# A change to a kernel

A Trainium2 kernel in raw Bass. Each change is traced through the code before it is run; then its result is given, and at the end why.

## The inputs

From the reference program:

~~~python
D_MODEL = 1024
BATCH = 1
SEQ = 256
DEPTH = 2
MEM_LEN = 256
N_BRANCHES = 4
MIX_WIDTH = D_MODEL // N_BRANCHES
HEAD_DIM = 64
MIX_HEADS = MIX_WIDTH // HEAD_DIM
NSA_CMP_LEN = 32
NSA_CMP_STRIDE = 16
NSA_SLC_LEN = 64
NSA_TOP_N = 8
NSA_WINDOW = 512
Q_BLOCK = 128
FORCE_BONUS = 1e4
N_BUCKETS = 32
MAX_DISTANCE = 128
RET_CHUNK = 128
ROPE_BASE = 10000.0
RET_NORM_EPS = 1e-5
RWKV_DECAY_LORA = 32
RWKV_AAA_LORA = 32
RWKV_GATE_LORA = 64
RWKV_GN_EPS = 64e-5
RWKV_SIZES = (MIX_WIDTH, MIX_WIDTH, MIX_WIDTH, RWKV_DECAY_LORA, RWKV_AAA_LORA, RWKV_GATE_LORA)
RWKV_COLS = sum(RWKV_SIZES)
CONV_WIDTH = 3
XA_HEADS = 4
XA_HEAD_DIM = D_MODEL // XA_HEADS
D_FF = 4 * D_MODEL
IN_SIZES = (MIX_WIDTH, 6 * HEAD_DIM, 3 * MIX_HEADS, 4 * MIX_WIDTH, RWKV_COLS, 3 * MIX_WIDTH, N_BRANCHES * D_MODEL)
IN_COLS = sum(IN_SIZES)
RMS_EPS = 1e-6
NEG_INF = -1e30
DEPTH_2 = 1
D_MIX = D_MODEL
SB_HEAD_DIM = 64
D_SB = D_MIX // 2
SB_HEADS = D_SB // SB_HEAD_DIM
BLOCK_Q = 128
LRU_BLOCKS = 4
def setup_inputs(seed=0):
    out = dict(first_inputs(seed))
    for name, value in second_inputs(seed + 1).items():
        if name != "x":
            out[name + "_2"] = value
    return out
def setup_inputs(seed=0):
    import zlib
    import numpy as np
    out = dict(_drawn_inputs(seed))
    spreads = {}
    factors = {'nsa_cmp_pe': 4.692,
     'ret_norm_g': 5.121,
     'rwkv_w2': 3.081,
     'rwkv_a0': 2.768,
     'rwkv_k_k': 5.525,
     'rwkv_k_a': 4.495,
     'rwkv_ln_g': 5.468,
     'rwkv_ln_b': 5.367,
     'ln_xa_pre': 2.763,
     'ln_xa_post': 2.814,
     'ln_mlp_pre': 2.766,
     'ln_mlp_post': 2.922,
     'q_norm_g_2': 8.0,
     'k_norm_g_2': 6.375,
     'lru_conv_b_2': 6.573,
     'lru_wa_2': 2.692,
     'lru_ba_2': 22.869,
     'lru_bx_2': 8.0,
     'conf_dw_b_2': 5.305,
     'conf_ln_g_2': 4.628,
     'conf_ln_b_2': 64.0,
     'conf_pw_b_2': 6.47,
     'norm2_g_2': 4.125}
    for name, (base, spread) in spreads.items():
        noise = np.random.default_rng([zlib.crc32(name.encode()), seed]).standard_normal(out[name].shape)
        drawn = base * np.exp(spread * noise) if base else spread * noise
        out[name] = jnp.asarray(drawn.astype(out[name].dtype))
    for name, factor in factors.items():
        out[name] = (out[name] * factor).astype(out[name].dtype)
    return out
~~~

## The kernel

This version passes the check below. Parts that the changes do not touch are left out, as marked.

~~~python
import math
from contextlib import ExitStack
import numpy as np
import concourse.bass as bass
from concourse import mybir
F32 = mybir.dt.float32
FR = mybir.dt.float32r
ALU = mybir.AluOpType
ACT = mybir.ActivationFunctionType
AX = mybir.AxisListType
MUL, ADD, SUB, MAX = ALU.mult, ALU.add, ALU.subtract, ALU.max
RING = 5
UNIT = 2048
ARENA = 17600
NEG = -1e30
LOOK = 2
MORE = 3
CAP = 64
class Cols:
    def __init__(self, items):
        self.at, self.n = {}, 0
        for name, n in items:
            self.at[name] = (self.n, n)
            self.n += n
SHAPE_COLS = Cols([("ident", 128), ("rev", 128), ("rot", 128), ("bones", 128), ("ones", 128),
                   ("tri_ge", 128), ("iota", 64), ("s_lt_t", 128), ("s_le_t", 128), ("bdiag", 128),
                   ("lev", 7 * 128), ("rowf", 2), ("eps6", 1), ("eps5", 1), ("eps64", 1)])
ONCE_COLS = Cols([("causal", 384), ("onehot", 512), ("dec", 4 * 384), ("cos", 256), ("sin", 256)])
LAYER_ITEMS = [("g_mix", 8), ("g_xa", 8), ("g_mem", 8), ("g_mlp", 8), ("pe", 32), ("ret_g", 2),
               ("mu", 7), ("w0", 2), ("a0", 2), ("k_k", 2), ("k_a", 2), ("r_k", 2), ("ln_g", 2),
               ("ln_b", 2), ("lora", 256), ("conv", 6)]
PAR_COLS = Cols([(f"{n}{l}", c) for l in range(2) for n, c in LAYER_ITEMS]
                + [("rel", 4)])
PAR2_COLS = Cols([("g1", 8), ("g2n", 8), ("qg", 1), ("kg", 1), ("cw", 8), ("cb", 2),
                   ("wa", 256), ("wx", 256), ("ba", 2), ("bx", 2), ("lam", 2), ("dw", 62), ("db", 2),
                   ("lng", 2), ("lnb", 2), ("pw", 512), ("pb", 2), ("og", 8), ("rt", 288)])
def shape_constants():
    c = np.zeros((128, SHAPE_COLS.n), np.float32)
    once = np.zeros((128, ONCE_COLS.n), np.float32)
    def put(name, a):
        arr, cols = (c, SHAPE_COLS) if name in SHAPE_COLS.at else (once, ONCE_COLS)
        o, n = cols.at[name]
        arr[:a.shape[0], o:o + n] = a
    p = np.arange(128)
    eye = np.eye(128, dtype=np.float32)
    put("ident", eye)
    put("rev", eye[::-1])
    rot = np.zeros((128, 128), np.float32)
    for m in range(128):
        d = m % 64
        if d < 32:
            rot[m + 32, m] = -1.0
        else:
            rot[m - 32, m] = 1.0
    put("rot", rot)
    blk = (p[:, None] // 64 == p[None, :] // 64).astype(np.float32)
    put("bones", blk)
    put("bdiag", blk)
    put("ones", np.ones((128, 128), np.float32))
    put("tri_ge", (p[:, None] >= p[None, :]).astype(np.float32))
    put("iota", np.tile(np.arange(CAP, dtype=np.float32), (128, 1)))
    put("s_lt_t", (p[:, None] < p[None, :]).astype(np.float32))
    put("s_le_t", (p[:, None] <= p[None, :]).astype(np.float32))
    half = 32
    inv = (np.float32(10000.0) ** (-np.arange(half, dtype=np.float32) / np.float32(half))).astype(np.float32)
    ang = np.arange(256, dtype=np.float32)[:, None] * inv[None, :]
    put("cos", np.cos(ang).astype(np.float32).T[p % 32])
    put("sin", np.sin(ang).astype(np.float32).T[p % 32])
    m = np.arange(384)
    put("causal", np.where(m[None, :] > 128 + p[:, None], np.float32(NEG), np.float32(0)))
    lev = np.zeros((128, 7, 128), np.float32)
    for i in range(7):
        s = 1 << i
        a, b = p[:, None], p[None, :]
        lev[:, i, :] = (a // (2 * s) == b // (2 * s)) & (a % (2 * s) < s) & (b % (2 * s) >= s)
    put("lev", lev.reshape(128, -1))
    dist = np.maximum(255 - np.arange(512), 0)
    nf = np.maximum(dist, 1).astype(np.float32)
    large = 16 + (np.log(nf / np.float32(16)) / np.float32(math.log(8.0)) * np.float32(16)).astype(np.int32)
    bucket = np.where(dist < 16, dist, np.minimum(large, 31))
    put("onehot", (np.arange(32)[:, None] == bucket[None, :]).astype(np.float32))
    put("rowf", np.stack([(p >= 31), np.ones(128)], 1).astype(np.float32))
    dec = np.zeros((128, 4, 384), np.float64)
    for h in range(4):
        lg = math.log(1.0 - 2.0 ** (-5.0 - h))
        for c0, (s0, t0, n) in ((0, (0, 0, 256)), (256, (128, 128, 128))):
            d = (t0 + np.arange(n))[None, :] - (s0 + p)[:, None]
            dec[:, h, c0:c0 + n] = np.where(d >= 0, np.exp(np.maximum(d, 0) * lg) * 0.125, 0.0)
    put("dec", dec.reshape(128, -1).astype(np.float32))
    for nm, v in (("eps6", 1e-6), ("eps5", 1e-5), ("eps64", 64e-5)):
        put(nm, np.full((128, 1), v, np.float32))
# ... lines 92 to 107 left out
def pieces():
    big, wide, half = [(8, 256)] * 2, [(4, 512)] * 2, [(2, 1024)] * 2
    out = []
    for _ in range(2):
        out += [big, [(8, 128), (8, 140)], big, big, big, [(8, 256), (8, 128)], big, [(8, 256)]]
        out += [big] * 8 + [half] * 2 + [big] * 10 + [big] + ([big, wide] * 7) + [wide]
    out += [big] * 7
    out += [big] * 2 + [big, big, wide] * 31 + [wide]
    return out
class Stream:
    def __init__(self, key):
        self.key, self.n, self.ops = key, 0, []
    def put(self, fn, deps, inc=True):
        self.ops.append((tuple(d for d in deps if d is not None), fn, inc))
        if inc:
            self.n += 1
        return (self.key, self.n)
    def now(self):
        return (self.key, self.n) if self.n else None
    def play(self, eng, sems, flag, flag_token):
        seen = {}
        self.run(eng, sems, self.ops, seen)
        eng.wait_ge(sems[flag_token[0]], flag_token[1])
        v = eng.value_load(flag, min_val=0, max_val=1)
        with eng.If(v == 0):
            self.run(eng, sems, self.paths[0], dict(seen))
        with eng.Else():
            self.run(eng, sems, self.paths[1], dict(seen))
    def run(self, eng, sems, ops, seen):
        for deps, fn, inc in ops:
            need = {}
            for k, v in deps:
                need[k] = max(need.get(k, 0), v)
            for k, v in need.items():
                if seen.get(k, 0) < v:
                    eng.wait_ge(sems[k], v)
                    seen[k] = v
            if fn is None:
# ... lines 146 to 149 left out
def build(nc, W, CW, CS, CO, PR, PR2, GB, x_in, mem_in, out, scratch, bias_d, gate_d, dbg):
    ctx = ExitStack()
    with ctx:
        def sb(name, n):
            return ctx.enter_context(nc.sbuf_tensor(name, [128, n], F32))
# ... lines 155 to 157 left out
        X = sb("resid", 2048)
        hl = ctx.enter_context(nc.sbuf_tensor("hl", [128, 3 * 4096], FR))
        ht = ctx.enter_context(nc.sbuf_tensor("ht", [128, 4096], FR))
        ax = ctx.enter_context(nc.sbuf_tensor("ax", [128, 4096], FR))
        arena = sb("arena", ARENA)
        psum = ctx.enter_context(nc.psum_tensor("psum", [128, 8, 512], F32))
        P, A, V, G, S, D = (Stream(k) for k in "PAVGSD")
        sems = {k: ctx.enter_context(nc.semaphore(f"s_{k}")) for k in "PAVGSD"}
        dma_n = {}
        def dma(stream, key, dst, src, deps=()):
            if key not in sems:
                sems[key] = ctx.enter_context(nc.semaphore(f"s_{key}"))
                dma_n[key] = 0
            dma_n[key] = dma_n.get(key, 0) + 16
            sem = sems[key]
            stream.put(lambda e: e.dma_start(dst, src).then_inc(sem, 16), deps, inc=False)
            return (key, dma_n[key])
        def C(name):
            o, n = SHAPE_COLS.at[name]
            return cst[:, o:o + n]
        def R(name):
            if name in PAR_COLS.at:
                o, n = PAR_COLS.at[name]
                return par[:, o:o + n]
            o, n = PAR2_COLS.at[name]
            return par2[0][:, o:o + n]
        par2 = [None]
        def vt(o, a, b, op, *deps):
            return V.put(lambda e: e.tensor_tensor(o, a, b, op), (V.now(), *deps))
        def vs(o, a, s1, s2, op0, op1, *deps):
            if s2 is None:
                return V.put(lambda e: e.tensor_scalar(o, a, s1, None, op0), (V.now(), *deps))
            return V.put(lambda e: e.tensor_scalar(o, a, s1, s2, op0, op1), (V.now(), *deps))
        def vst(o, a, s, b, op0, op1, *deps):
            return V.put(lambda e: e.scalar_tensor_tensor(out=o, in0=a, scalar=s, in1=b, op0=op0, op1=op1),
                         (V.now(), *deps))
        def vc(o, a, *deps):
            return V.put(lambda e: e.tensor_copy(o, a), (V.now(), *deps))
        def vr(o, a, op, *deps):
            return V.put(lambda e: e.tensor_reduce(o, a, AX.X, op), (V.now(), *deps))
        def vrec(o, a, *deps):
            return V.put(lambda e: e.reciprocal(o, a), (V.now(), *deps))
        def vset(o, v, *deps):
            return V.put(lambda e: e.memset(o, v), (V.now(), *deps))
        def act(o, a, f, *deps, bias=0.0, scale=1.0, acc=None):
            if acc is None:
                return A.put(lambda e: e.activation(o, a, f, bias=bias, scale=scale), (A.now(), *deps))
            return A.put(lambda e: e.activation(o, a, f, bias=bias, scale=scale, accum_out=acc), (A.now(), *deps))
        def ac(o, a, *deps):
            return A.put(lambda e: e.activation(o, a, ACT.Copy), (A.now(), *deps))
        def mm(o, pairs, *deps, start=True, stop=True, skip=False):
            n = len(pairs)
            for i, (a, b) in enumerate(pairs):
                tok = P.put(lambda e, a=a, b=b, i=i: e.matmul(o, a, b, start=start and i == 0,
                                                              stop=stop and i == n - 1, skip_group_check=skip),
                            deps if i == 0 else (), inc=i == n - 1)
            return tok
        def tr(o, a, *deps):
            return P.put(lambda e: e.transpose(o, a, C("ident")), deps)
        free = [(i, None) for i in range(8)]
        def bank():
            return free.pop(0)
        def give(b, tok):
            free.append((b, tok))
# ... lines 222 to 224 left out
        def fetch(n, slot, *deps):
            u = wr["fetched"]
            if u >= len(units):
                return
            k, w = units[u]
            dst = slot[:, 0:k * w]
            src = bass.AP(tensor=W.tensor, offset=wr["o"], ap=[[k * w, 128], [1, k * w]])
            landed[u] = (n, slot, dma(S, f"w{n}", dst, src, deps))
            wr["fetched"], wr["o"] = u + 1, wr["o"] + 128 * k * w
        def split():
            u = wr["split"]
            wr["split"] = u + 1
            n_, slot, t = landed[u]
            k, w = units[u]
            n, s = k * w, u % 3
            raw = slot[:, 0:n]
            hi, lo = hl[:, 4096 * s:4096 * s + n], hl[:, 4096 * s + 2048:4096 * s + 2048 + n]
            a = ac(hi, raw, t, hl_free[s])
            v = vt(lo, raw, hi.bitcast(F32), SUB, a, t)
            ready[u] = (hi.rearrange("p (k n) -> p k n", k=k), lo.rearrange("p (k n) -> p k n", k=k), v)
            fetch(n_, slot, a, v)
        def unit():
            u = wr["unit"]
            while wr["split"] <= min(u + LOOK, len(units) - 1):
                split()
            return ready[u]
        def done(tok):
            hl_free[wr["unit"] % 3] = tok
            wr["unit"] += 1
        def mm3(o, ops, *deps, start=True, stop=True):
            pairs = []
            for (ah, al_), (bh, bl) in ops:
                pairs += [(ah, bh), (ah, bl), (al_, bh)]
            return mm(o, pairs, *deps, start=start, stop=stop)
        def cut(dst, src, *deps):
            a = ac(dst[0], src, *deps)
            return vt(dst[1], src, dst[0].bitcast(F32), SUB, a)
        ar = {"n": 0}
        def al(*dims):
            n = int(np.prod(dims))
            o = ar["n"]
            ar["n"] += n
            ar["m"] = max(ar.get("m", 0), ar["n"])
            v = arena[:, o:o + n]
            if len(dims) == 2:
                v = v.rearrange("p (a b) -> p a b", a=dims[0])
            if len(dims) == 3:
                v = v.rearrange("p (a b c) -> p a b c", a=dims[0], b=dims[1])
            return v
        def again(ap, c):
            dims = "p a b -> p (a b)"
            return ap.rearrange(dims)[:, 512 * c:512 * c + 512].rearrange("p (h n) -> p h n", h=4)
        def barrier(*more):
            toks = [q.now() for q in (P, A, V, G)] + list(more)
            for q in (A, V, D):
                q.put(None, toks, inc=False)
            ar["n"] = 0
        def dump(name, ap):
            if name in dbg:
                t = dma(D, "dbg", dbg[name], ap, [q.now() for q in (P, A, V, G)])
                for q in (P, A, V, G):
                    q.put(None, (t,), inc=False)
# ... lines 287 to 290 left out
        def pair8(t):
            return tuple(t[:, 2048 * i:2048 * i + 2048].rearrange("p (k t) -> p k t", k=8) for i in range(2))
# ... lines 293 to 295 left out
        for q in (P, A, V, G):
            q.put(None, (t_cst, t_par, t_x, t_once), inc=False)
        def rsq(o, a, scale, eps, *deps):
            t = act(o, a, ACT.Sqrt, *deps, bias=C(eps), scale=scale)
            return vrec(o, o, t)
        def norm_T(src, dst, gname, junk, rs, xn, full=None):
            for t in range(2):
                a = act(junk, src[:, t, :], ACT.Square, V.now(), acc=rs[:, t:t + 1])
            rsq(rs[:, 2:4], rs[:, 0:2], 1.0 / 1024, "eps6")
            if full is None:
                full = al(8, 256)
            for t in range(2):
                v = vs(xn[:, t, :], src[:, t, :], rs[:, 2 + t:3 + t], None, MUL, None)
                for j in range(2):
                    b, r = bank()
                    for k in range(4):
                        p = tr(psum[:, b, 128 * k:128 * k + 128], xn[:, t, 512 * j + 128 * k:512 * j + 128 * k + 128],
                               *((v, r) if k == 0 else ()))
                    pv = psum[:, b, :].rearrange("p (k n) -> p k n", k=4)
                    sl = (slice(None), slice(4 * j, 4 * j + 4), slice(128 * t, 128 * t + 128))
                    v2 = vt(full[sl], pv, R(gname)[:, 4 * j:4 * j + 4].unsqueeze(2).broadcast_to([128, 4, 128]), MUL, p)
                    give(b, v2)
                    last = cut((dst[0][sl], dst[1][sl]), full[sl], v2)
            return last
        def post_add(banks, gb, tgb, toks, rs, tmp):
            for t in range(2):
                for j in range(2):
# ... lines 323 to 333 left out
        def tok_out(lhs, *deps):
            banks, toks = [[bank() for _ in range(2)] for _ in range(2)], [[None] * 2 for _ in range(2)]
            for q in range(4):
                wh, wl, tw = unit()
                j, c = q // 2, 256 * (q % 2)
                for t in range(2):
                    b, r = banks[t][j]
                    ts = slice(128 * t, 128 * t + 128)
                    toks[t][j] = mm3(psum[:, b, c:c + 256], [((lhs[0][:, k, ts], lhs[1][:, k, ts]), (wh[:, k, :], wl[:, k, :]))
                                                             for k in range(8)], r, tw, *deps)
                done(toks[1][j])
            return [[b for b, _ in row] for row in banks], toks
        def proj(rhs, *deps):
            wh, wl, tw = unit()
            b, r = bank()
            for q in range(wh.shape[2] // 128):
                cs = slice(128 * q, 128 * q + 128)
                tok = mm3(psum[:, b, 256 * q:256 * q + 256],
                          [((wh[:, k, cs], wl[:, k, cs]), (rhs[0][:, k, :], rhs[1][:, k, :])) for k in range(8)],
                          r, tw, *deps)
            done(tok)
            return b, tok
        def proj_rows(rhs, *deps):
            wh, wl, tw = unit()
            b, r = bank()
            w = wh.shape[2]
            for t in range(2):
                ts = slice(128 * t, 128 * t + 128)
                tok = mm3(psum[:, b, 256 * t:256 * t + w],
                          [((rhs[0][:, k, ts], rhs[1][:, k, ts]), (wh[:, k, :], wl[:, k, :])) for k in range(8)],
                          r, tw, *deps)
            done(tok)
            return b, tok
        def kview(w, k=8):
            return w.rearrange("p (k n) -> p k n", k=k)
        def half(b, q=None):
            v = psum[:, b, :].rearrange("p (q n) -> p q n", q=2)
            return v if q is None else v[:, q, :]
        def head_stats(src, eps, scale, sqb, rb, *deps):
            v = vt(sqb, src, src, MUL, *deps)
            b, r = bank()
            p = mm(psum[:, b, :], [(C("bones"), sqb.rearrange("p a b -> p (a b)"))], v, r)
            a = act(rb, half(b), ACT.Sqrt, p, V.now(), bias=C(eps), scale=scale)
            give(b, a)
            return vrec(rb, rb, a)
        def head_norm(o, eps, cen, sqb, rb, *deps):
            b, r = bank()
            p = mm(psum[:, b, :], [(C("bones"), o.rearrange("p a b -> p (a b)"))], r, *deps)
            v = vst(cen, half(b), -1.0 / 64, o, MUL, ADD, p)
            give(b, v)
            head_stats(cen, eps, 1.0 / 64, sqb, rb)
            return vt(cen, cen, rb, MUL)
        def gpost(l, i):
            gbt = al(1024)
            return gbt, dma(D, "gb", gbt, GB[l * 3 + i:l * 3 + i + 1, :].broadcast_to([128, 1024]))
        for n in range(RING):
            fetch(n, ring[:, UNIT * n:UNIT * n + UNIT])
        rowb = al(512)
        b, r = bank()
        p = mm(psum[0:4, b, :], [(R("rel")[0:32, :], onehot[0:32, :])], r)
        a = ac(rowb[0:4, :], psum[0:4, b, :], p)
        give(b, a)
        t1 = dma(D, "hk", scratch, rowb[0:4, :], (a,))
        hank = al(4, 384)
        t2 = dma(D, "hk", hank, bass.AP(tensor=scratch.tensor, offset=0, ap=[[1, 128], [512, 4], [1, 384]]), (t1,))
        bm = al(4, 384)
        for h in range(4):
# ... lines 401 to 403 left out
            give(b, v)
        t_bias = dma(D, "hk", bias_d, bm, (v,))
        t_gl = []
        for l in range(2):
            barrier(t_bias)
            oT = [tuple(ax[:, 1024 * m + 512 * i:1024 * m + 512 * i + 512].rearrange("p (j n) -> p j n", j=2)
                        for i in range(2)) for m in range(4)]
            base = 0
            junk, rs, xn = al(1024), al(8), al(2, 1024)
            th = norm_T(Xv, hTv, f"g_mix{l}", junk, rs, xn)
            barrier()
            zr = al(7, 257)
# ... lines 416 to 423 left out
            def f_raw(i):
                b, tok = proj(hTv)
                got["raw", i] = ac(raw[:, i:i + 2, :], half(b), tok)
                give(b, got["raw", i])
            def f_g():
                b, tok = proj(hTv)
                a = act(gth, half(b), ACT.Tanh, tok, scale=0.5)
                v = vst(gs, gth, 1.0, half(b), ADD, MUL, a)
                give(b, v)
            def f_v():
                b, tok = proj_rows(hTv)
                got["rv"] = ac(rv, half(b), tok)
                give(b, got["rv"])
            def f_zr(i):
                b, tok = proj(hTv)
                m = min(2, 7 - i)
                got["zr"] = ac(zr[:, i:i + m, 1:257], half(b)[:, 0:m, :], tok)
                give(b, got["zr"])
            def f_bc(i):
                b, tok = proj(hTv)
                got["bc"] = ac(bc[:, i:i + 2, :], half(b), tok)
                give(b, got["bc"])
            def f_u():
                b, tok = proj(hTv)
                v = vt(u[:, :, 2:258], half(b), bc[:, 2:4, :], MUL, tok, got["bc"])
                give(b, v)
            def f_gate(g):
                b, tok = proj(hTv)
                a = act(stg[g % 2], half(b), ACT.Tanh, tok, sent.get(g - 2), scale=0.5)
                give(b, a)
                sent[g] = dma(D, f"g{g % 2}", gate_d[:, 512 * g:512 * g + 512],
                              stg[g % 2].rearrange("p a b -> p (a b)"), (a, *t_gl))
            todo += [(f_raw, 0), (f_raw, 2), (f_g,), (f_v,)] + [(f_zr, i) for i in (0, 2, 4, 6)]
            todo += [(f_bc, 0), (f_bc, 2), (f_u,)] + [(f_gate, g) for g in range(16)]
            def fill(n, keep=0):
                while n and len(todo) > keep:
                    f_, *arg = todo.pop(0)
                    f_(*arg)
                    n -= 1
# ... lines 463 to 500 left out
            VB = al(4, 64)
# ... lines 502 to 739 left out
            M = {}
# ... lines 741 to 797 left out
            for c in range(2):
# ... lines 799 to 828 left out
                a2 = ac(yT[:, :, cs], psum[:, b, 0:256].rearrange("p (a n) -> p a n", a=2), tok)
                give(b, a2)
                if c == 0:
                    b, r = bank()
                    for j in range(2):
                        js = slice(128 * j, 128 * j + 128)
                        tok = mm(psum[:, b, js], [(tm["b"][:, c, js], Ub[:, js]), (tm["k"][:, c, js], tm["v"][:, c, js])],
                                 r, a)
                    for j in range(2):
                        v = vst(Ms[:, j, :], psum[:, b, 128 * j:128 * j + 128], midv[:, j, c, 4:5], C("bdiag"),
                                MUL, MUL, tok)
                    give(b, v)
            head_norm(yT, "eps64", t1_, t2_, Ep.rearrange("p (a c) b -> p a (c b)", a=2), a2)
            for j in range(2):
                vs(t1_[:, j, :], t1_[:, j, :], R(f"ln_g{l}")[:, j:j + 1], R(f"ln_b{l}")[:, j:j + 1], MUL, ADD)
            vt(t1_, t1_, bon, ADD)
            v = vt(t1_, t1_, gg, MUL)
            toT[2] = cut(oT[2], t1_, v)
            fill(19)
            barrier()
# ... lines 849 to 855 left out
            v = vt(xt, xt, bc[:, 0:2, :], MUL)
            toT[3] = cut(oT[3], xt, v)
            Gt = al(32, 256)
            for m in range(4):
                got["gl", m] = dma(D, f"gl{m}", Gt[:, 8 * m:8 * m + 8, :].rearrange("p a b -> p (a b)"),
                                      gate_d[:, 2048 * m:2048 * m + 2048], (sent[14], sent[15]))
            t_gl = [got["gl", m] for m in range(4)]
# ... lines 863 to 954 left out
            def up(g):
                for i in (0, 2):
                    b, tok = proj(hTv, th)
                    a = act(rl, half(b), ACT.Relu, tok, V.now())
                    give(b, a)
                    v = vt(sq, rl, rl, MUL, a)
                    v = cut(tuple(x[:, i:i + 2, :] for x in hh[g % 2]), sq, v, tokd[g % 2])
                return v
            def down(g, v):
                for j in range(2):
                    wh, wl, tw = unit()
                    for t in range(2):
                        ts = slice(128 * t, 128 * t + 128)
                        b, r = acc[t][j]
                        tok = mm3(psum[:, b, :], [((hh[g % 2][0][:, k, ts], hh[g % 2][1][:, k, ts]),
                                                   (wh[:, k, :], wl[:, k, :])) for k in range(4)],
                                  r, tw, v, start=g == 0, stop=g == 7)
                        tl[t][j] = tok
                    done(tok)
                tokd[g % 2] = tok
# ... lines 975 to 995 left out
        junk, rs, xn = al(1024), al(8), al(2, 1024)
        th = norm_T(Xv, hTv, "g1", junk, rs, xn)
# ... lines 998 to 1154 left out
        for i, n in enumerate((4, 2, 2)):
            v = vt(sqa[:, 0:n, :], yc[i], yc[i], MUL)
            b, r = bank()
            p = mm(psum[:, b, 0:256], [(C("ones"), sqa[:, j, :]) for j in range(n)], r, v)
            a = act(t2[:, 0, :], psum[:, b, 0:256], ACT.Sqrt, p, bias=C("eps6"), scale=1.0 / (128 * n))
            give(b, a)
            vrec(t2[:, 0, :], t2[:, 0, :], a)
            vt(yc[i], yc[i], t2[:, 0:1, :].broadcast_to([128, n, 256]), MUL)
            for j in range(n):
                q = (0, 4, 6)[i] + j
                v = vs(yc[i][:, j, :], yc[i][:, j, :], R("og")[:, q:q + 1], None, MUL, None)
            q = (0, 4, 6)[i]
            v = cut(tuple(x[:, q:q + n, :] for x in axv), yc[i], v)
        banks, toks = tok_out(axv, v)
        for t in range(2):
            for j in range(2):
                xs = Xv[:, t, 512 * j:512 * j + 512]
                v = vt(xs, xs, psum[:, banks[t][j], :], ADD, toks[t][j])
                give(banks[t][j], v)
        dump("x_mid", X[:, :])
        barrier()
        al(PAR2_COLS.n)
        for n in range(MORE):
            fetch(RING + n, al(UNIT), *[q.now() for q in (P, A, V)])
        junk, rs, xn, hf = al(1024), al(8), al(2, 1024), al(8, 256)
        th = norm_T(Xv, hTv, "g2n", junk, rs, xn, hf)
        lg, oh, l3, s4, gw = al(2, 36), al(2, 4), al(2, 32), al(2, 16), al(2, 32)
        oh1, mk_, posm, flg = al(2, 32), al(2, 32), al(2, 32), al(4)
        rt = R("rt").rearrange("p (k n) -> p k n", k=8)
        b, r = bank()
        for t in range(2):
            tok = mm(psum[:, b, 64 * t:64 * t + 36], [(hf[:, k, 128 * t:128 * t + 128], rt[:, k, :]) for k in range(8)],
                     r, th)
        a = ac(lg, psum[:, b, 0:128].rearrange("p (t n) -> p t n", t=2)[:, :, 0:36], tok)
        give(b, a)
        def col(i):
            return s4[:, :, i:i + 1]
        vr(col(0), lg[:, :, 0:4], MAX, a)
        vt(oh, lg[:, :, 0:4], col(0).broadcast_to([128, 2, 4]), ALU.is_equal)
        v = vt(lg[:, :, 0:4], lg[:, :, 0:4], col(0).broadcast_to([128, 2, 4]), SUB)
        a = act(lg[:, :, 0:4], lg[:, :, 0:4], ACT.Exp, v)
        vr(col(1), lg[:, :, 0:4], ADD, a)
        vrec(col(1), col(1))
        vs(oh, oh, -1.0, 1e30, ADD, MUL)
        for t in range(2):
            vt(l3[:, t, :].rearrange("p (g e) -> p g e", g=4), lg[:, t, 4:36].rearrange("p (g e) -> p g e", g=4),
               oh[:, t, :].unsqueeze(2).broadcast_to([128, 4, 8]), ADD)
        vr(col(2), l3, MAX)
        vt(oh1, l3, col(2).broadcast_to([128, 2, 32]), ALU.is_equal)
        vst(l3, oh1, -2e30, l3, MUL, ADD)
        vr(col(3), l3, MAX)
        vt(gw, l3, col(3).broadcast_to([128, 2, 32]), ALU.is_equal)
        v = vt(col(4), col(3), col(2), SUB)
        a = act(col(4), col(4), ACT.Exp, v)
# ... lines 1209 to 1220 left out
        tok = mm(psum[:, b, 64:96], [(C("ones"), mk_[:, 0, :]), (C("ones"), mk_[:, 1, :])])
# ... lines 1222 to 1244 left out
        def finish(tok, after):
            for q in (P, A, V, G):
                q.put(None, (tok,) if q is A else (), inc=False)
            t_out = dma(A, "out", out.rearrange("b (t p) d -> p (b t) d", t=2), Xv, (tok,))
            A.put(None, (t_out,), inc=False)
            D.put(None, [(k, dma_n[k]) for k in ("hk", "gb", "dec", "bm", "cw", "mem", "p2", "cs", "g0", "g1", "gl0", "gl1", "gl2", "gl3", "dbg") if k in dma_n], inc=False)
            assert wr["unit"] == len(units), (wr["unit"], len(units))
            for q in (P, A, V, G, S, D):
                q.paths.append(q.ops)
        for q in (P, A, V, G, S, D):
            q.paths = []
        begin()
        acc = [[bank() for _ in range(2)] for _ in range(2)]
        tacc = [[None] * 2 for _ in range(2)]
        OH = [al(2, 128) for _ in range(2)]
        OG = [al(2, 128) for _ in range(2)]
        XF = junk.rearrange("p (k n) -> p k n", k=8)
        XE = [tuple(ax[:, 2048 * g + 1024 * i:2048 * g + 1024 * i + 1024].rearrange("p (k t) -> p k t", k=8)
                    for i in range(2)) for g in range(2)]
        aT = [tuple(ht[:, 512 * g + 256 * i:512 * g + 256 * i + 256].rearrange("p (k t) -> p k t", k=4)
                    for i in range(2)) for g in range(2)]
        sgm = al(512)
        YE = [hf.rearrange("p k t -> p (k t)")[:, 1024 * i:1024 * i + 1024] for i in range(2)]
        SE = [al(2, 128) for _ in range(2)]
        tx, ty, t_read, t_at = {}, {}, {}, {}
        def gather(p):
            i = p % 2
            for t in range(2):
                for e in range(2):
                    x_ = posm[:, t, 2 * p + e:2 * p + e + 1]
                    v = vs(OH[i][:, t, CAP * e:CAP * e + CAP], C("iota"), x_, None, ALU.is_equal, None,
                           t_read.get(("oh", p - 2)))
                    g = gw[:, t, 2 * p + e:2 * p + e + 1]
                    vg_ = vs(OG[i][:, t, CAP * e:CAP * e + CAP], OH[i][:, t, CAP * e:CAP * e + CAP], g, None, MUL, None,
                             t_read.get(("og", p - 2)))
            for j in range(2):
                b, r = bank()
                for k in range(4):
                    c = 512 * j + 128 * k
                    tok = mm(psum[:, b, 128 * k:128 * k + 128], [(xn[:, t, c:c + 128], OH[i][:, t, :]) for t in range(2)],
                             r, v)
                js = slice(4 * j, 4 * j + 4)
                v2 = vt(XF[:, js, :], psum[:, b, :].rearrange("p (k n) -> p k n", k=4),
                        R("g2n")[:, js].unsqueeze(2).broadcast_to([128, 4, 128]), MUL, tok)
                give(b, v2)
                v2 = cut(tuple(x[:, js, :] for x in XE[i]), XF[:, js, :], v2, t_read.get(("x", p - 2)))
            t_read["oh", p] = tok
            tx[p] = v2
            b, r = bank()
            for t in range(2):
                tok = tr(psum[:, b, 128 * t:128 * t + 128], OG[i][:, t, :], r, vg_)
            t_read["og", p] = tok
            a = ac(SE[i], psum[:, b, 0:256].rearrange("p (t n) -> p t n", t=2), tok, t_read.get(("s", p - 2)))
            give(b, a)
            t_at["s", p] = a
        def gate_up(e):
            p, i = e // 2, e % 2
            bs = []
            for q in range(2):
                b, r = bank()
                for c in range(2):
                    wh, wl, tw = unit()
                    tok = mm3(psum[0:CAP, b, 256 * c:256 * c + 256],
                              [(tuple(x[:, k, CAP * i:CAP * i + CAP] for x in XE[p % 2]), (wh[:, k, :], wl[:, k, :]))
                               for k in range(8)], r, tw, tx[p])
                    done(tok)
                bs.append((b, tok))
            t_read["x", p] = tok
            a = act(sgm[0:CAP, :], psum[0:CAP, bs[0][0], :], ACT.Tanh, bs[0][1], V.now(), P.now(), scale=0.5)
            v = vst(sgm[0:CAP, :], sgm[0:CAP, :], 1.0, psum[0:CAP, bs[0][0], :], ADD, MUL, a)
            give(bs[0][0], v)
            v = vt(sgm[0:CAP, :], sgm[0:CAP, :], psum[0:CAP, bs[1][0], :], MUL, tok)
            give(bs[1][0], v)
            t_at["g", e] = v
        def turn(e):
            i = e % 2
            b, r = bank()
            for k in range(4):
                tok = P.put(lambda eng, k=k: eng.transpose(psum[:, b, CAP * k:CAP * k + CAP],
                                                           sgm[0:CAP, 128 * k:128 * k + 128], C("ident")[0:CAP, 0:CAP]),
                            (r, t_at["g", e]))
            v = cut(aT[i], psum[:, b, 0:4 * CAP].rearrange("p (k n) -> p k n", k=4), tok, t_read.get(("a", e - 2)))
            give(b, v)
            t_at["a", e] = v
        def down_(e):
            p, i = e // 2, e % 2
            for j in range(2):
                wh, wl, tw = unit()
                b, r = bank()
                tok = mm3(psum[0:CAP, b, :], [(tuple(x[:, k, :] for x in aT[i]), (wh[:, k, :], wl[:, k, :]))
                                              for k in range(4)], r, tw, t_at["a", e])
                done(tok)
                a = ac(YE[p % 2][CAP * i:CAP * i + CAP, 512 * j:512 * j + 512], psum[0:CAP, b, :], tok,
                       t_read.get(("s", p - 2)))
                give(b, a)
            t_read["a", e] = tok
            t_at["y", p] = a
        def scatter(p):
            i = p % 2
            for j in range(2):
                for t in range(2):
                    b, r = acc[t][j]
                    tok = mm(psum[:, b, :], [(SE[i][:, t, :], YE[i][:, 512 * j:512 * j + 512])], r, t_at["y", p], t_at["s", p],
                             start=p == 0, stop=p == 15)
                    tacc[t][j] = tok
            t_read["s", p] = tok
        gather(0)
        gate_up(0)
        for e in range(32):
            turn(e)
            if e < 31:
                gate_up(e + 1)
            if e % 2 == 0 and e:
                scatter(e // 2 - 1)
            if e % 2 == 0 and e < 30:
                gather(e // 2 + 1)
            down_(e)
        scatter(15)
        for t in range(2):
            for j in range(2):
                xs = Xv[:, t, 512 * j:512 * j + 512]
                v = vt(xs, xs, psum[:, acc[t][j][0], :], ADD, tacc[t][j])
        finish(v, None)
        begin()
        th_ = [tuple(ax[:, 2048 * g + 1024 * i:2048 * g + 1024 * i + 1024].rearrange("p (k t) -> p k t", k=4)
                     for i in range(2)) for g in range(2)]
        sg = al(4, 256)
        tokd = [None, None]
        def expert_in(e):
            for i in (0, 2):
                b1, tok = proj(hTv)
                s_ = sg[:, i:i + 2, :]
                a = act(s_, half(b1), ACT.Tanh, tok, V.now(), scale=0.5)
                v = vst(s_, s_, 1.0, half(b1), ADD, MUL, a)
                give(b1, v)
            for i in (0, 2):
                b2, tok = proj(hTv)
                s_ = sg[:, i:i + 2, :]
                v = vt(s_, s_, half(b2), MUL, tok)
                give(b2, v)
# ... lines 1385 to 1410 left out
        @block.sync
        def _(eng):
            S.play(eng, sems, flag[0:1, :], t_flag)
        @block.gpsimd
        def _(eng):
            D.play(eng, sems, flag[0:1, :], t_flag)
        @block.scalar
        def _(eng):
            A.play(eng, sems, flag[0:1, :], t_flag)
        @block.tensor
        def _(eng):
            P.play(eng, sems, flag[0:1, :], t_flag)
        @block.vector
        def _(eng):
            V.play(eng, sems, flag[0:1, :], t_flag)
def tiles(v, n):
    return np.asarray(v).reshape(n, 128).T
def pack_params(i):
    c1 = np.zeros((128, PAR_COLS.n), np.float32)
    c2 = np.zeros((128, PAR2_COLS.n), np.float32)
    def put(name, a, r0=0):
        c, cols = (c1, PAR_COLS) if name in PAR_COLS.at else (c2, PAR2_COLS)
        o, n = cols.at[name]
        a = np.asarray(a)
        c[r0:r0 + a.shape[0], o:o + n] = a.reshape(a.shape[0], -1)
    for l in range(2):
        for nm, src in (("g_mix", "ln_mix_pre"), ("g_xa", "ln_xa_pre"), ("g_mem", "ln_mem"), ("g_mlp", "ln_mlp_pre")):
            put(f"{nm}{l}", tiles(i[src][l], 8))
        pe = i["nsa_cmp_pe"][l].T
        put(f"pe{l}", np.concatenate([pe, pe], 0))
        put(f"mu{l}", tiles(i["rwkv_mu"][l], 7))
        for nm, src in (("ret_g", "ret_norm_g"), ("w0", "rwkv_w0"), ("a0", "rwkv_a0"), ("k_k", "rwkv_k_k"),
                        ("k_a", "rwkv_k_a"), ("r_k", "rwkv_r_k"), ("ln_g", "rwkv_ln_g"), ("ln_b", "rwkv_ln_b")):
            put(f"{nm}{l}", tiles(i[src][l], 2))
        put(f"lora{l}", np.concatenate([i["rwkv_w2"][l], i["rwkv_a2"][l], i["rwkv_g2"][l]], 0))
        put(f"conv{l}", i["conv_w"][l].reshape(3, 2, 128).transpose(2, 0, 1))
    put("rel", i["rel_bias"])
    put("g1", tiles(i["norm1_g_2"][0], 8))
    put("g2n", tiles(i["norm2_g_2"][0], 8))
    put("qg", np.concatenate([i["q_norm_g_2"][0]] * 2)[:, None])
    put("kg", np.concatenate([i["k_norm_g_2"][0]] * 2)[:, None])
    put("cw", i["lru_conv_w_2"][0].reshape(4, 2, 128).transpose(2, 0, 1))
    put("cb", tiles(i["lru_conv_b_2"][0], 2))
    for nm, src in (("wa", "lru_wa_2"), ("wx", "lru_wx_2")):
        a = np.zeros((128, 2, 128), np.float32)
        for b in range(4):
            e = 64 * (b % 2)
            a[e:e + 64, b // 2, e:e + 64] = i[src][0, b]
        put(nm, a)
    put("ba", tiles(i["lru_ba_2"][0], 2))
    put("bx", tiles(i["lru_bx_2"][0], 2))
    put("lam", tiles(i["lru_lambda_2"][0], 2))
    put("dw", i["conf_dw_w_2"][0].reshape(31, 2, 128).transpose(2, 0, 1))
    put("db", tiles(i["conf_dw_b_2"][0], 2))
    put("lng", tiles(i["conf_ln_g_2"][0], 2))
    put("lnb", tiles(i["conf_ln_b_2"][0], 2))
    put("pw", i["conf_pw_w_2"][0].reshape(2, 128, 256).transpose(1, 0, 2))
    put("pb", tiles(i["conf_pw_b_2"][0], 2))
    put("og", tiles(i["out_norm_g_2"][0], 8))
    rt = np.concatenate([i["router_coarse_2"][0], i["router_fine_2"][0]], 1)
    put("rt", rt.reshape(8, 128, 36).transpose(1, 0, 2))
    return c1, c2
def pack_weights(i):
    plan, parts = pieces(), []
    def piece(*mats):
        group = plan[len(parts)]
        assert len(group) == len(mats)
        parts.append(np.concatenate([np.asarray(m).reshape(k, 128, w).transpose(1, 0, 2).reshape(-1)
                                     for (k, w), m in zip(group, mats)]))
    def halves(w, n):
        for j in range(n):
            piece(w[:, 512 * j:512 * j + 256], w[:, 512 * j + 256:512 * j + 512])
    cmp_w = np.zeros((2, 128, 32, 128), np.float32)
    for l in range(2):
        w = i["w_in"][l]
        for n, cc in enumerate(in_columns()):
            at = 128 if n == 1 else 256
            piece(*[w[:, c] for c in (cc[:at], cc[at:]) if len(c)])
        ck = i["nsa_cmp_w"][l, 0].transpose(1, 0, 2)
        cmp_w[l, 0:64, :, 0:64] = ck
        cmp_w[l, 0:64, :, 64:128] = ck
        cmp_w[l, 64:128, :, 0:64] = i["nsa_cmp_w"][l, 1].transpose(1, 0, 2)
        for m in (0, 2):
            piece(i["w_branch"][l, m], i["w_branch"][l, m + 1])
        halves(i["w_mix_out"][l], 2)
        halves(i["xa_wq"][l], 2)
        halves(i["xa_wkv"][l], 4)
        halves(i["xa_wo"][l], 2)
        w1, w2 = i["mlp_w1"][l], i["mlp_w2"][l]
        halves(w1, 1)
        for g in range(8):
            if g < 7:
                halves(w1[:, 512 * g + 512:], 1)
            piece(w2[512 * g:512 * g + 512, :512], w2[512 * g:512 * g + 512, 512:])
    halves(i["w_in_2"][0], 5)
    halves(i["w_out_2"][0], 2)
    def ei(e):
        halves(i["exp_w_gate_2"][0, e], 1)
        halves(i["exp_w_up_2"][0, e], 1)
    ei(0)
    for e in range(32):
        if e < 31:
            ei(e + 1)
        w = i["exp_w_down_2"][0, e]
        piece(w[:, :512], w[:, 512:])
    assert len(parts) == len(plan)
    return np.concatenate(parts), cmp_w.reshape(2, 128, 4096)
DEBUG = {}
def kernel(**inputs):
    import concourse.bacc as _bacc
    from concourse.bass_utils import run_bass_kernel_spmd as _run
    i = {k: np.asarray(v) for k, v in inputs.items()}
    cs, co = shape_constants()
    w, cw = pack_weights(i)
    p1, p2 = pack_params(i)
    arrays = {"W": w, "CW": cw, "CS": cs, "CO": co, "PR": p1, "PR2": p2,
              "GB": np.stack([i[n][l] for l in range(2) for n in ("ln_mix_post", "ln_xa_post", "ln_mlp_post")]),
              "x": i["x"], "mem": i["mem"]}
    nc = _bacc.Bacc("TRN2", target_bir_lowering=False, num_devices=1)
    aps = {k: nc.dram_tensor(k, v.shape, F32, kind="ExternalInput").ap() for k, v in arrays.items()}
    out = nc.dram_tensor("out", (1, 256, 1024), F32, kind="ExternalOutput").ap()
    scratch = nc.dram_tensor("scratch", (4, 512), F32, kind="Internal").ap()
    bias_d = nc.dram_tensor("bias_d", (128, 4, 384), F32, kind="Internal").ap()
    gate_d = nc.dram_tensor("gate_d", (128, 8192), F32, kind="Internal").ap()
    dbg = {k: nc.dram_tensor(f"dbg_{k}", (128, n), F32, kind="ExternalOutput").ap() for k, n in DEBUG.items()}
    build(nc, aps["W"], aps["CW"], aps["CS"], aps["CO"], aps["PR"], aps["PR2"], aps["GB"], aps["x"], aps["mem"], out, scratch, bias_d, gate_d, dbg)
    r = _run(nc, [arrays], core_ids=[0])
    return r.results[0]["out"]
~~~

## The check

Each version is built for the chip and then run in the instruction-level simulator with its race detector on. The run must end, and the outputs must be finite and agree with the reference within bounds. A version can fail by a data race, a semaphore race, a deadlock, NaN or inf, wrong values, a read of memory that it has not written, or a refusal by the build. The simulator fills memory that was never written with NaN and refuses most reads of bytes that still belong to an earlier tile.

## Change 1, to the kernel above

~~~diff
--- before.py
+++ after.py
@@ -23,7 +23,7 @@
             self.at[name] = (self.n, n)
             self.n += n
 SHAPE_COLS = Cols([("ident", 128), ("rev", 128), ("rot", 128), ("bones", 128), ("ones", 128),
-                   ("tri_ge", 128), ("iota", 64), ("s_lt_t", 128), ("s_le_t", 128), ("bdiag", 128),
+                   ("tri_ge", 128), ("iota", 64), ("fold", 64), ("s_lt_t", 128), ("s_le_t", 128),
                    ("lev", 7 * 128), ("rowf", 2), ("eps6", 1), ("eps5", 1), ("eps64", 1)])
 ONCE_COLS = Cols([("causal", 384), ("onehot", 512), ("dec", 4 * 384), ("cos", 256), ("sin", 256)])
 LAYER_ITEMS = [("g_mix", 8), ("g_xa", 8), ("g_mem", 8), ("g_mlp", 8), ("pe", 32), ("ret_g", 2),
@@ -55,10 +55,10 @@
     put("rot", rot)
     blk = (p[:, None] // 64 == p[None, :] // 64).astype(np.float32)
     put("bones", blk)
-    put("bdiag", blk)
     put("ones", np.ones((128, 128), np.float32))
     put("tri_ge", (p[:, None] >= p[None, :]).astype(np.float32))
     put("iota", np.tile(np.arange(CAP, dtype=np.float32), (128, 1)))
+    put("fold", (p[:, None] % 64 == np.arange(64)[None, :]).astype(np.float32))
     put("s_lt_t", (p[:, None] < p[None, :]).astype(np.float32))
     put("s_le_t", (p[:, None] <= p[None, :]).astype(np.float32))
     half = 32
@@ -383,9 +383,11 @@
             give(b, v)
             head_stats(cen, eps, 1.0 / 64, sqb, rb)
             return vt(cen, cen, rb, MUL)
+        def gains(i, gbt=None, *deps):
+            gbt = al(1024) if gbt is None else gbt
+            return gbt, dma(D, "gb", gbt, GB[i:i + 1, :].broadcast_to([128, 1024]), deps)
         def gpost(l, i):
-            gbt = al(1024)
-            return gbt, dma(D, "gb", gbt, GB[l * 3 + i:l * 3 + i + 1, :].broadcast_to([128, 1024]))
+            return gains(3 * l + i)
         for n in range(RING):
             fetch(n, ring[:, UNIT * n:UNIT * n + UNIT])
         rowb = al(512)
@@ -835,7 +837,7 @@
                         tok = mm(psum[:, b, js], [(tm["b"][:, c, js], Ub[:, js]), (tm["k"][:, c, js], tm["v"][:, c, js])],
                                  r, a)
                     for j in range(2):
-                        v = vst(Ms[:, j, :], psum[:, b, 128 * j:128 * j + 128], midv[:, j, c, 4:5], C("bdiag"),
+                        v = vst(Ms[:, j, :], psum[:, b, 128 * j:128 * j + 128], midv[:, j, c, 4:5], C("bones"),
                                 MUL, MUL, tok)
                     give(b, v)
             head_norm(yT, "eps64", t1_, t2_, Ep.rearrange("p (a c) b -> p a (c b)", a=2), a2)
@@ -1178,6 +1180,7 @@
             fetch(RING + n, al(UNIT), *[q.now() for q in (P, A, V)])
         junk, rs, xn, hf = al(1024), al(8), al(2, 1024), al(8, 256)
         th = norm_T(Xv, hTv, "g2n", junk, rs, xn, hf)
+        gx, t_gx = gains(6, junk, th)
         lg, oh, l3, s4, gw = al(2, 36), al(2, 4), al(2, 32), al(2, 16), al(2, 32)
         oh1, mk_, posm, flg = al(2, 32), al(2, 32), al(2, 32), al(4)
         rt = R("rt").rearrange("p (k n) -> p k n", k=8)
@@ -1258,12 +1261,13 @@
         tacc = [[None] * 2 for _ in range(2)]
         OH = [al(2, 128) for _ in range(2)]
         OG = [al(2, 128) for _ in range(2)]
-        XF = junk.rearrange("p (k n) -> p k n", k=8)
-        XE = [tuple(ax[:, 2048 * g + 1024 * i:2048 * g + 1024 * i + 1024].rearrange("p (k t) -> p k t", k=8)
-                    for i in range(2)) for g in range(2)]
+        XE = [ax[:, 2048 * g:2048 * g + 2048].rearrange("p (k e s t) -> p k e s t", k=8, e=2, s=2) for g in range(2)]
         aT = [tuple(ht[:, 512 * g + 256 * i:512 * g + 256 * i + 256].rearrange("p (k t) -> p k t", k=4)
                     for i in range(2)) for g in range(2)]
-        sgm = al(512)
+        gu = [al(2, 512) for _ in range(2)]
+        sg = al(256)
+        for t in range(2):
+            vt(xn[:, t, :], xn[:, t, :], gx, MUL, t_gx)
         YE = [hf.rearrange("p k t -> p (k t)")[:, 1024 * i:1024 * i + 1024] for i in range(2)]
         SE = [al(2, 128) for _ in range(2)]
         tx, ty, t_read, t_at = {}, {}, {}, {}
@@ -1283,11 +1287,11 @@
                     c = 512 * j + 128 * k
                     tok = mm(psum[:, b, 128 * k:128 * k + 128], [(xn[:, t, c:c + 128], OH[i][:, t, :]) for t in range(2)],
                              r, v)
-                js = slice(4 * j, 4 * j + 4)
-                v2 = vt(XF[:, js, :], psum[:, b, :].rearrange("p (k n) -> p k n", k=4),
-                        R("g2n")[:, js].unsqueeze(2).broadcast_to([128, 4, 128]), MUL, tok)
+                for e in range(2):
+                    v2 = cut(tuple(XE[i][:, 4 * j:4 * j + 4, e, s_, :] for s_ in range(2)),
+                             psum[:, b, :].rearrange("p (k e t) -> p k e t", k=4, e=2)[:, :, e, :],
+                             tok, t_read.get(("x", p - 2)))
                 give(b, v2)
-                v2 = cut(tuple(x[:, js, :] for x in XE[i]), XF[:, js, :], v2, t_read.get(("x", p - 2)))
             t_read["oh", p] = tok
             tx[p] = v2
             b, r = bank()
@@ -1297,35 +1301,32 @@
             a = ac(SE[i], psum[:, b, 0:256].rearrange("p (t n) -> p t n", t=2), tok, t_read.get(("s", p - 2)))
             give(b, a)
             t_at["s", p] = a
-        def gate_up(e):
+        def gate_up(e, q):
             p, i = e // 2, e % 2
-            bs = []
-            for q in range(2):
-                b, r = bank()
-                for c in range(2):
-                    wh, wl, tw = unit()
-                    tok = mm3(psum[0:CAP, b, 256 * c:256 * c + 256],
-                              [(tuple(x[:, k, CAP * i:CAP * i + CAP] for x in XE[p % 2]), (wh[:, k, :], wl[:, k, :]))
-                               for k in range(8)], r, tw, tx[p])
-                    done(tok)
-                bs.append((b, tok))
+            b, r = bank()
+            for c in range(2):
+                wh, wl, tw = unit()
+                tok = mm(psum[:, b, 256 * c:256 * c + 256],
+                         [(XE[p % 2][:, k, i, :, :].rearrange("p s t -> p (s t)"), w[:, k, :])
+                          for k in range(8) for w in (wh, wl)], r, tw, tx[p])
+                done(tok)
             t_read["x", p] = tok
-            a = act(sgm[0:CAP, :], psum[0:CAP, bs[0][0], :], ACT.Tanh, bs[0][1], V.now(), P.now(), scale=0.5)
-            v = vst(sgm[0:CAP, :], sgm[0:CAP, :], 1.0, psum[0:CAP, bs[0][0], :], ADD, MUL, a)
-            give(bs[0][0], v)
-            v = vt(sgm[0:CAP, :], sgm[0:CAP, :], psum[0:CAP, bs[1][0], :], MUL, tok)
-            give(bs[1][0], v)
-            t_at["g", e] = v
+            a = ac(gu[i][:, q, :], psum[:, b, :], tok, t_at.get(("f", e - 2)))
+            give(b, a)
+            t_at["g", e] = a
         def turn(e):
             i = e % 2
             b, r = bank()
-            for k in range(4):
-                tok = P.put(lambda eng, k=k: eng.transpose(psum[:, b, CAP * k:CAP * k + CAP],
-                                                           sgm[0:CAP, 128 * k:128 * k + 128], C("ident")[0:CAP, 0:CAP]),
-                            (r, t_at["g", e]))
-            v = cut(aT[i], psum[:, b, 0:4 * CAP].rearrange("p (k n) -> p k n", k=4), tok, t_read.get(("a", e - 2)))
+            for q in range(2):
+                for k in range(4):
+                    tok = mm(half(b, q)[:, CAP * k:CAP * k + CAP], [(gu[i][:, q, 128 * k:128 * k + 128], C("fold"))],
+                             r, t_at["g", e])
+            t_at["f", e] = tok
+            a = act(sg, half(b, 0), ACT.Tanh, tok, V.now(), scale=0.5)
+            vst(sg, sg, 1.0, half(b, 0), ADD, MUL, a)
+            v = vt(sg, sg, half(b, 1), MUL)
             give(b, v)
-            t_at["a", e] = v
+            t_at["a", e] = cut(aT[i], sg.rearrange("p (k n) -> p k n", k=4), v, t_read.get(("a", e - 2)))
         def down_(e):
             p, i = e // 2, e % 2
             for j in range(2):
@@ -1349,11 +1350,14 @@
                     tacc[t][j] = tok
             t_read["s", p] = tok
         gather(0)
-        gate_up(0)
+        gate_up(0, 0)
+        gate_up(0, 1)
         for e in range(32):
+            if e < 31:
+                gate_up(e + 1, 0)
             turn(e)
             if e < 31:
-                gate_up(e + 1)
+                gate_up(e + 1, 1)
             if e % 2 == 0 and e:
                 scatter(e // 2 - 1)
             if e % 2 == 0 and e < 30:
@@ -1524,7 +1528,8 @@
     w, cw = pack_weights(i)
     p1, p2 = pack_params(i)
     arrays = {"W": w, "CW": cw, "CS": cs, "CO": co, "PR": p1, "PR2": p2,
-              "GB": np.stack([i[n][l] for l in range(2) for n in ("ln_mix_post", "ln_xa_post", "ln_mlp_post")]),
+              "GB": np.stack([i[n][l] for l in range(2) for n in ("ln_mix_post", "ln_xa_post", "ln_mlp_post")]
+                           + [i["norm2_g_2"][0]]),
               "x": i["x"], "mem": i["mem"]}
     nc = _bacc.Bacc("TRN2", target_bir_lowering=False, num_devices=1)
     aps = {k: nc.dram_tensor(k, v.shape, F32, kind="ExternalInput").ap() for k, v in arrays.items()}
~~~

### Trace

1. The hunks in order.
- Constants: `bdiag` (128 columns) goes and `fold` (64) comes; `fold[p, n]` is 1 where `p % 64 == n`.
- `gains`: a DMA on `D`, semaphore `gb`, with optional target and deps. `gpost` calls it.
- RWKV: `C("bdiag")` becomes `C("bones")`.
- After `norm_T`: `gains(6, junk, th)` loads a gain row into `junk`.
- Setup of the expert path: `XF` and `sgm` go; `XE` becomes (k, e, s, t); `gu` (2 x 1024) and `sg` (256) come; `xn` is scaled in place.
- `gather`: four `cut`s straight from PSUM.
- `gate_up(e, q)`: one bank, 128 output rows, `ac` into `gu`.
- `turn`: fold matmuls, then the activation, then `cut` into `aT`.
- Main loop: `gate_up` is split around `turn`.
- `GB` gains a seventh row.

2. Constants. `put("bones", blk)` and the old `put("bdiag", blk)` wrote the same matrix, so the RWKV mask is unchanged. `fold` has its `put`, and its 128x64 shape matches 64 columns. Left-out lines cannot be searched for another `bdiag`; the only printed reader is converted.

3. Does the DMA into `junk` race with Square? `junk` is written twice by `A` in `norm_T`. `th` is the last `cut`'s `V` token; its `V` instruction waits `a`, an `A` token after both Squares, and `act`/`ac` each wait `A.now()`. So `D` starts after the writes. Row 6 exists, since the stack has 6 + 1 rows, and the old indices 3l + i are unchanged. Earlier `gb` increments belong to gain loads, issued on the same queue; `post_add` is partly left out, so its wait is not visible. On the other path nobody reads `gx`, but `finish` makes `D` wait for all of `dma_n["gb"]`, so nothing is left in flight.

4. Is `xn` overwritten while still read? Its readers in `norm_T` are PE transposes. Each group's `vt(full[sl], pv, ..., p)` waits for the group's last transpose, and the scaling comes later on `V`, each op waiting `V.now()`. In `gather`, the matmuls wait `v`, a later `V` token, so they see scaled rows. The product is the same as before: the gain multiplies the feature before a one-hot selection instead of after it. The other path uses `hTv`, made before the scaling.

5. Space, since 512 floats became 2304. `PAR2_COLS.n` is 1424. Three units make 7568; `junk, rs, xn, hf` add 5128, giving 12696. `lg..gw` add 240 and `oh1..flg` 196, giving 13132. `OH`, `OG` add 1024, `gu` 2048, `sg` 256, `SE` 512: 16972 floats, or 67888 bytes, of 70400. That leaves 2512 bytes. `begin` and parts of the router are left out; the printed allocations fit.

6. `XE` arithmetic: 8 x 2 x 2 x 64 = 2048 columns per pair, two pairs filling `ax`. For j = 0, e = 1 the destination is [128, 4, 64] with row step 256, and the source view `p k e t` at e = 1 is also [128, 4, 64]. High parts are FR outputs of `ac`; the low part is `vt(src, hi)` with one PSUM input, within the VectorE limit of one such tensor.

7. Do those cuts meet in one PSUM bank? For e = 0, `A` copies, then `V` subtracts after `a`. For e = 1, `A`'s copy waits `tok`, `A.now()` and the pair's old reader, not the e = 0 subtraction. So `V` reading e = 0 columns and `A` reading e = 1 columns of one bank are unordered and likely overlap. The Trainium skill's PSUM page says ScalarE-read with VectorE-read in one bank and quadrant collides on silicon, even at disjoint columns. No byte is written by either access, so this is not a data hazard in the ordinary sense; whether the detector counts read against read is not shown. It stays an open risk. `give(b, v2)` itself is sound: the last `V` op follows both `A` copies and all earlier `V` ops.

8. `gate_up`. The stationary operand `XE[:, k, i, :, :]` merges to 128 contiguous columns: rows 0-63 are high, 64-127 low. Summing over `wh` and `wl` gives hi·w above and lo·w below; their sum includes the old three products plus lo·lo. Both operands are FR. Each c is a finished group before the next starts, so the start flag's clearing of the bank's bits leaves the c = 0 data. `ac` fills all 128 rows and 512 columns of `gu[i][:, q]`.

9. `turn`. Output [128, 64] = gu-slice.T @ `fold`, that is row n plus row n + 64 of feature 128k + m, the old transposed layout with the two parts added. Eight slices of 64 fill the bank exactly. Every group is one matmul, so start flags harm nothing. Tanh, `(tanh + 1) * gate`, then `* up` repeat the old formula. `A` reads the bank first, `V` after `a`, and `give` follows the last `V` read.

10. Reuse of `sg` and `gu`. The next `turn`'s Tanh waits `V.now()`, covering the low subtraction, and `A.now()`, covering the high copy. `gu[i]` for e is written with `t_at.get(("f", e - 2))`: at e = 2, `gate_up(2, 0)` runs in trip 1, after `turn(0)` set `("f", 0)`. The later `sg = al(4, 256)` rebinds the name only after all `turn` calls; the emitted lambdas already hold their operands.

11. Loop order. Before it: `gate_up(0, 0)`, `(0, 1)`. Trip 0: `gate_up(1, 0)`, `turn(0)`, `gate_up(1, 1)`, `gather(1)`, `down_(0)`. Units go gate, up, down, matching `[big, big, wide] * 31 + [wide]`. In trip 1, `gate_up(2, 0)` finds `tx[1]` set in trip 0. In trip 14, `gather(8)` waits `("x", 6)`, set last by `gate_up(13, 1)` in trip 12. Trip 31 issues `turn`, then `down_`. All tokens used are from earlier puts, so the waits have no cycle. Each function takes and returns banks beside the four accumulators, leaving four to rotate.

12. Weighing. Values, shapes, unit order and reuse close by named lines. The riskiest new access is the pair of `cut`s sharing a bank in `gather`; the written and read bytes are ordered by `a`, `tok` and `give(b, v2)`, but the read-read overlap would matter if bank conflicts between two readers are flagged. Unseen arena allocations beyond 628 floats are a smaller risk. The forecast is a pass, with a data race by bank conflict as the main alternative.

Verdict before the run: it passes the check (chance of passing: 66 in 100).

### Result

The version failed with a data race.

~~~text
PsumBankConflict: PSUM bank conflict (core 0): Activation READ(psum) and the earlier DVE READ(psum) both use PSUM bank 5, partitions 0-31, and nothing orders them: the earlier instruction is DVE instruction #1194 and engine Activation is only synchronized with DVE instructions through #1192.
Prior Instruction I-31425 : DVE TensorTensor wait:S[s_A]>=697 out=[dt.float32r@ax_set+64:[[4096, 128], [256, 4], [1, 64]]] in=[dt.float32@psum_set+2560:[[4096, 128], [128, 4], [1, 64]], dt.float32@ax_set:[[4096, 128], [256, 4], [1, 64]]] op=AluOpType.subtract  update:S[s_V]++1
Current Instruction I-4136 : ACT Activation wait:S[s_A]>=697 out=[dt.float32r@ax_set+128:[[4096, 128], [256, 4], [1, 64]]] in=[dt.float32@psum_set+2624:[[4096, 128], [128, 4], [1, 64]], 0, 1, 0] func=ActivationFunctionType.Copy  update:S[s_A]++1
~~~

## Trying a fix

Step 7 found it. The DVE subtract reads bank 5 at 2560 for `e = 0`; the Activation copy reads 2624 for `e = 1`. That copy waits A 697, but needs the subtraction's V token. Passing `V.now()` to each `cut` supplies it.

~~~diff
--- before.py
+++ after.py
@@ -1291,5 +1291,5 @@
                     v2 = cut(tuple(XE[i][:, 4 * j:4 * j + 4, e, s_, :] for s_ in range(2)),
                              psum[:, b, :].rearrange("p (k e t) -> p k e t", k=4, e=2)[:, :, e, :],
-                             tok, t_read.get(("x", p - 2)))
+                             tok, V.now(), t_read.get(("x", p - 2)))
                 give(b, v2)
             t_read["oh", p] = tok
~~~

At `e = 1`, `V.now()` is evaluated before the new subtraction is put, so it names the `e = 0` subtraction; the copy then follows that read. The token is always an earlier put, so no cycle arises, and no space is added. `turn` and `gate_up` already order their bank readers. What remains is a fault that this stop hid, such as in `turn`, or in left-out allocations or numerical bounds. A pass is likely. Chance of passing: 86 in 100.

The patched version passed the check.

The run confirms that the bank race is gone and nothing behind it fails the check; the patched version was not run on a chip. The patch cures the fault and gives up the overlap of the second copy with the first subtraction. It also orders more than needed: the `e = 0` copy now waits for the latest VectorE write, to `OG` at j = 0 or of j = 0's last subtraction at j = 1.

## Why change 1 failed

Two engines may not use one PSUM bank and quadrant unordered, reads included: the message and the Trainium skill's PSUM page both say so. Before the change one VectorE `vt(XF[:, js, :], ...)` read the bank, and `cut` then split `XF` in SBUF. A run on a chip could go wrong: that page measured `PSUM_COLLISION` for ScalarE-read with VectorE-read, disjoint columns included, with mostly wrong data for the readers.

The trace in hindsight. Step 7 found the pair, then called it "not a data hazard in the ordinary sense" and left it open because "whether the detector counts read against read is not shown". The first does not make the pair safe: the PSUM page it cited says colliding readers mostly get wrong data. The second is true of the printed check, but it is no reason to expect a pass where that page forbids the overlap. Step 12 repeated the dismissal and forecast a pass.

The sum of 16972 floats in step 5, the unit order in step 11 and the `("f", e - 2)` and `("x", 6)` tokens in steps 10 and 11 recount correctly, and the patched version passed with all of them unchanged.

To carry over. Check that accesses by two different engines to one PSUM bank and quadrant are ordered, reads against reads included. When a helper that reads PSUM on ScalarE and then on VectorE is called more than once there, the second ScalarE read and the first VectorE read must be ordered; disjoint columns and read-only access do not excuse it.
